# A change to a kernel

A Trainium2 kernel in raw Bass. Each change is traced through the code before it is run; then its result is given, and at the end why.

## The inputs

From the reference program:

~~~python
D_MODEL = 1024
BATCH = 1
SEQ = 256
DEPTH = 2
GRID_W = 64
CTX_LEN = 256
N_MIXERS = 2
N_HYENA = (DEPTH + N_MIXERS - 1) // N_MIXERS
N_MLSTM = DEPTH // N_MIXERS
N_SUB = 3
N_MOD = 3 * N_SUB
D_FF = 2816
NORM_EPS = 1e-6
POS_BASE = 10000.0
HY_ORDER = 2
HY_SHORT = 3
HY_EMB = 33
HY_BANDS = (HY_EMB - 1) // 2
HY_FILT_HIDDEN = 64
HY_DECAY_SLOW = -math.log(1e-2) / 1.5
HY_DECAY_FAST = -math.log(1e-2) / 0.3
ML_INNER = 2 * D_MODEL
ML_HEADS = 4
ML_HEAD_DIM = ML_INNER // ML_HEADS
ML_QKV_BLOCK = 4
ML_CONV = 3
ML_CHUNK = 64
ML_NORM_EPS = 1e-5
ML_FGATE_BIAS_LO = 3.0
ML_FGATE_BIAS_HI = 6.0
kernel_name = 'hyena_mlstm_macaron_dit'
~~~

The reference program's inputs, by name, type and shape:

~~~text
x: float32 [1, 256, 1024]
c: float32 [1, 1024]
ctx: float32 [1, 256, 1024]
c_ctx: float32 [1024]
ada_w: float32 [2, 1024, 9216]
ada_b: float32 [2, 9216]
norm_g: float32 [2, 3, 1024]
final_g: float32 [1024]
ffn_w_in: float32 [2, 2, 1024, 5632]
ffn_w_out: float32 [2, 2, 2816, 1024]
hy_w_in: float32 [1, 1024, 3072]
hy_b_in: float32 [1, 3072]
hy_conv_w: float32 [1, 3, 3072]
hy_conv_b: float32 [1, 3072]
hy_f_w1: float32 [1, 33, 64]
hy_f_b1: float32 [1, 64]
hy_f_w2: float32 [1, 64, 64]
hy_f_b2: float32 [1, 64]
hy_f_w3: float32 [1, 64, 4096]
hy_f_b3: float32 [1, 4096]
hy_f_freq: float32 [1, 2, 64]
hy_log_decay: float32 [1, 2, 2, 1024]
hy_skip: float32 [1, 2, 1024]
hy_w_out: float32 [1, 1024, 1024]
hy_b_out: float32 [1, 1024]
ml_w_up: float32 [1, 1024, 4096]
ml_conv_w: float32 [1, 3, 2048]
ml_conv_b: float32 [1, 2048]
ml_w_q: float32 [1, 512, 4, 4]
ml_w_k: float32 [1, 512, 4, 4]
ml_w_v: float32 [1, 512, 4, 4]
ml_w_gate: float32 [1, 6144, 16]
ml_b_gate: float32 [1, 16]
ml_norm_g: float32 [1, 2048]
ml_skip: float32 [1, 2048]
ml_w_down: float32 [1, 2048, 1024]
~~~

## The kernel

This version passes the check below. Parts that the changes do not touch are left out, as marked.

~~~python
import math
from contextlib import ExitStack
import numpy as np
import concourse.bass as bass
from concourse import mybir
F32 = mybir.dt.float32
F32R = mybir.dt.float32r
ALU = mybir.AluOpType
ACT = mybir.ActivationFunctionType
P = 128
D = 1024
KT = D // P
CTX = 256
LAT = 256
TOK = CTX + LAT
# ... lines 16 to 20 left out
BLK = 2048
# ... lines 22 to 24 left out
HT = DH // P
IT = INNER // P
FILT = 64
EMB = 33
BANDS = (EMB - 1) // 2
NSUB = 6
# ... lines 31 to 37 stand in the diff
N_BLOCKS = 172
def column_places():
    at, n = {}, 0
    for name, k in (("norm_g", 48), ("final_g", 8), ("hy_b_in", 24), ("hy_conv_w", 72), ("hy_conv_b", 24),
                    ("hy_skip", 16), ("hy_b_out", 8), ("ml_conv_w", 48), ("ml_conv_b", 16), ("ml_norm_g", 16),
                    ("ml_skip", 16), ("ada_b", 144), ("cond", 16), ("f_freq", 2), ("f_b1", 1), ("f_b2", 1),
                    ("b_gate", 4), ("mean_w", 1), ("eps_norm", 1), ("eps_ml", 1), ("eps_filt", 1),
# ... lines 45 to 48 left out
def build(nc, dram):
    at, n_vec = column_places()
    with ExitStack() as ctx:
# ... lines 52 to 59 left out
        def sem(name):
            return ctx.enter_context(nc.semaphore(name))
        h = fixed("h", [P, KT, TOK])
        act_at = place[0]
        act_hi = fixed("act_hi", [P, KT, TOK], F32R)
        act_lo = fixed("act_lo", [P, KT, TOK], F32R)
        w_raw = fixed("w_raw", [P, 2, BLK])
        w_hi_at = place[0]
        w_hi = fixed("w_hi", [P, 2, BLK], F32R)
        w_lo_at = place[0]
        w_lo = fixed("w_lo", [P, 2, BLK], F32R)
# ... lines 71 to 73 left out
        scratch = fixed("scratch", [P, 24, TOK])
# ... lines 75 to 81 left out
        coef_a = fixed("coef_a", [P, NSUB, KT, 2])
        coef_g = fixed("coef_g", [P, NSUB, KT, 2])
        ident = fixed("ident", [P, P])
        ones = fixed("ones", [P, P])
        cols4 = fixed("cols4", [P, 2, 4])
        cond_pad = fixed("cond_pad", [P, KT, 32])
        rnorm = fixed("rnorm", [P, 2, KT])
        assert place[0] <= nc.sbuf_usable_end, place[0] - nc.sbuf_usable_end
        def col(name, i=0, n=1):
            return vec[:, at[name] + i:at[name] + i + n]
        hidden = scratch
        silu_g = over("silu_g", [P, 2, TOK], tmp_at)
# ... lines 94 to 96 left out
        ada_prod = over("ada_prod", [P, D], scr_at + FT * TOK * 4)
        nrm = scr_at + 32768
        tn = over("tn", [P, 4, TOK], nrm)
        sq = over("sq", [P, 2, TOK], nrm + 8192)
        diag = over("diag", [P, 4, P], nrm + 12288)
        sq_sum = over("sq_sum", [P, TOK], nrm + 14336)
# ... lines 103 to 106 left out
        pos = over("pos", [P, KT, LAT], scr_at + 32768)
# ... lines 108 to 110 left out
        hsq = over("hsq", [P, 3, 2, TOK], act_at + 12288)
# ... lines 112 to 123 left out
        gb = over("gb", [P, KT, 2], tmp_at + 6144)
# ... lines 125 to 129 left out
        score = over("score", [P, HEADS, 2, TOK], scr_at)
        xs = over("xs", [P, IT, LAT], scr_at + 16384)
        xc_head = over("xc_head", [P, HT, TOK], scr_at + 32768)
        q_head = over("q_head", [P, HT, LAT], scr_at + 40960)
        xc = over("xc", [P, 2, TOK], scr_at + 45056)
        bd = over("bd", [P, 2, HT, 3, P], ada_at)
        zs = over("zs", [P, IT, LAT], scr_at + 32768)
        row_i = over("row_i", [P, 2, TOK], tmp_at)
        row_f = over("row_f", [P, 2, TOK], tmp_at + 4096)
        row_c = over("row_c", [P, 2, TOK], ada_at)
        row_d = over("row_d", [P, 2, TOK], ada_at + 4096)
        row_e = over("row_e", [P, 2, TOK], ada_at + 8192)
        row_g = over("row_g", [P, 2, TOK], ada_at + 12288)
        gsum = over("gsum", [P, TOK], ada_at + 12288)
        mask = over("mask", [P, 2, P], ada_at + 14336)
        pd = [over("pd0", [P, 2, TOK], tmp_at), over("pd1", [P, 2, TOK], ada_at + 4096)]
        w_comb = over("w_comb", [P, IT, 2, 16], tmp_at + 4160)
        ht = [over(f"ht{j}", [P, KT, TOK], act_at + 16384 * j)[:, :, 0:CTX] for j in range(2)]
# ... lines 148 to 150 left out
        out_sb = over("out_sb", [P, KT, LAT], scr_at)
        ps = ctx.enter_context(nc.psum_tensor("ps", [P, 8, 512], F32))
        s_const, s_tok, s_pos = sem("const_loaded"), sem("tokens_loaded"), sem("pos_loaded")
        s_mlp, s_fdft = sem("mlp_loaded"), sem("filter_dft_loaded")
        s_w3 = [sem(f"w3_loaded{u}") for u in range(4)]
        s_decay = [sem(f"decay_loaded{u}") for u in range(4)]
        s_dft, s_bdt, s_mask, s_out = sem("dft_loaded"), sem("gate_w_loaded"), sem("mask_loaded"), sem("out_stored")
        w_loaded = [sem("w_loaded0"), sem("w_loaded1")]
        w_hi_done, w_lo_done, w_used = sem("w_hi_done"), sem("w_lo_done"), sem("w_used")
        ada_loaded = [sem(f"ada_loaded{s}") for s in range(5)]
        ada_used, ada_evac, ada_cols, ada_mods = sem("ada_used"), sem("ada_evac"), sem("ada_cols"), sem("ada_mods")
        cond_zero, cond_ready = sem("cond_zero"), sem("cond_ready")
        cond_loaded, cond_rows = sem("cond_rows_loaded"), sem("cond_rows_ready")
        adaw_loaded = [sem("adaw_loaded0"), sem("adaw_loaded1")]
        adaw_used, scales_ready, gates_ready = sem("adaw_used"), sem("scales_ready"), sem("gates_ready")
        h_ready, sq_ready, ss_done, std_ready = sem("h_ready"), sem("sq_ready"), sem("ss_done"), sem("std_ready")
# ... lines 167 to 172 stand in the diff
        f_pe, f_act, f_dve = sem("filter_pe"), sem("filter_act"), sem("filter_dve")
        pad_zero, pad_ready, conv_step = sem("pad_zero"), sem("pad_ready"), sem("conv_step")
        t_done, t_evac, fwd_done, fwd_evac = sem("t_done"), sem("t_evac"), sem("fwd_done"), sem("fwd_evac")
        pw_done, inv_done, z_done, hy_step = sem("pw_done"), sem("inv_done"), sem("z_done"), sem("hy_step")
        comb_step = sem("comb_step")
        kd_ready, kd_done, k_folded, odd_ready = sem("kd_ready"), sem("kd_done"), sem("k_folded"), sem("odd_ready")
        masked = sem("masked")
        bd_loaded = [sem("bd_loaded0"), sem("bd_loaded1")]
        xm_ready, xc_step, xc_ready, xs_done = sem("xm_ready"), sem("xc_step"), sem("xc_ready"), sem("xs_done")
        m_done, m_evac, q_done, q_evac = sem("m_done"), sem("m_evac"), sem("q_done"), sem("q_evac")
        v_done, v_evac, gates_out = sem("v_done"), sem("v_evac"), sem("gates_out")
        sc_done, sc_evac, z_evac = sem("sc_done"), sem("sc_evac"), sem("z_evac")
        sel_done, row_act, row_dve = sem("sel_done"), sem("row_act"), sem("row_dve")
        rcol_done, rcol_ready, bc_done, a_dve, a_exp = (
            sem("rcol_done"), sem("rcol_ready"), sem("bc_done"), sem("a_dve"), sem("a_exp"))
        pt_done, pt_evac, pv_done, pv_evac, stat_done = (
            sem("pt_done"), sem("pt_evac"), sem("pv_done"), sem("pv_evac"), sem("stat_done"))
        hn_norm = sem("hn_norm")
        hn_std, hn_ready, hnt_done, ym_step, ym_ready = (
            sem("hn_std"), sem("hn_ready"), sem("hnt_done"), sem("ym_step"), sem("ym_ready"))
        out_ready = sem("out_ready")
        IN_BEFORE = [0, 11, 15, 26, 37, 45]
# ... lines 195 to 202 stand in the diff
            ("zero", "gsum0", "gsum1", "i0", "f0", "i1", "f1", "abs", "lf", "cum0", "cum1", "cum2", "cum3", "g",
             "max0", "max1", "max2", "max3", "m"))}
        PE_F = {s: i + 1 for i, s in enumerate(
            ["mlp0", "mlp1", "taps0_0", "taps0_1",
             "taps1_0", "im0", "re0", "taps1_1", "sums0",
# ... lines 208 to 216 left out
        DVE_F = {s: i + 1 for i, s in enumerate(
            ["ones_row"] + [f"arg{g}_{k}" for g in range(2) for k in range(7)]
            + ["taps0_0", "taps0_1", "diff0", "sum0", "half0", "all0", "im0",
               "taps1_0", "re0", "taps1_1", "diff1", "sum1", "half1", "all1", "im1",
               "taps2_0", "re1", "taps2_1", "diff2", "sum2", "half2", "all2", "im2",
               "taps3_0", "re2", "taps3_1", "hadd0", "diff3", "sum3", "hadd1", "hadd2", "hsum", "half3", "all3", "im3",
               "re3", "skip", "rstd", "folded"])}
        A_STEPS = 9
        R = slice(0, HEADS)
        block = ctx.enter_context(nc.Block())
        @block.sync
        def _(sp):
            def load_w(g, i=0):
                if g >= 2:
                    sp.wait_ge(w_lo_done, g - 1 + 2 * i)
                src = dram["w_stream"][g] if isinstance(i, int) else \
                    dram["w_stream"][bass.ds(g + 2 * i, 1)].rearrange("a p n -> (a p) n")
                sp.dma_start(w_raw[:, g % 2, :], src).then_inc(w_loaded[g % 2], 16)
# ... lines 235 to 240 left out
            def filter_unit(u):
# ... lines 242 to 245 left out
                sp.dma_start(edecay[:, u % 2].rearrange("p d c -> p (d c)"),
                             dram["log_decay"][u].to_broadcast([P, 1024])).then_inc(s_decay[u], 16)
# ... lines 248 to 250 left out
            sp.dma_start(ones[:], dram["ones"]).then_inc(s_const, 16)
            sp.dma_start(ident[:], dram["ident"]).then_inc(s_const, 16)
# ... lines 253 to 260 left out
            sp.wait_ge(w_used, G_HYOUT)
# ... lines 262 to 286 left out
            for k in (0, KT // 2):
                sp.wait_ge(out_ready, k + KT // 2)
                sp.dma_start(dram["out"][:, k:k + KT // 2], out_sb[:, k:k + KT // 2]).then_inc(s_out, 16)
            sp.wait_ge(s_out, 32)
        @block.gpsimd
        def _(pool):
# ... lines 293 to 298 left out
            pool.dma_start(cond_bc[:].rearrange("p c k -> p (c k)"),
                           dram["cond_rows"].to_broadcast([P, 2 * D])).then_inc(cond_loaded, 16)
# ... lines 301 to 309 left out
            for it in range(8):
                hd, jt = it // 2, it % 2
                now, rest = slice(CTX + jt * P, CTX + jt * P + P), slice(CTX + P, TOK)
                pool.wait_ge(sc_evac, hd + 1)
                if jt == 0:
                    pool.tensor_copy(h[:, it, P:CTX], score[:, hd, jt, rest])
# ... lines 316 to 324 left out
        def _(act):
            def split_w(g, i=0):
                if g >= N_BLOCKS:
                    return
                act.wait_ge(w_loaded[g % 2], 16 * (g // 2 + 1) + 16 * i)
                if g >= 2:
                    act.wait_ge(w_used, g - 1 + 2 * i)
                act.activation(w_hi[:, g % 2, :], w_raw[:, g % 2, :], ACT.Copy).then_inc(w_hi_done, 1)
# ... lines 333 to 347 stand in the diff
                else:
                    act.wait_ge(scales_ready, n)
                for k in range(KT):
                    act.wait_ge(tn_ready, 8 * n + k + 1)
                    for c, cd in SEQS:
                        if c.start >= cols.start:
                            last = act.activation(act_hi[:, k, c], tn[:, k % 4, c], ACT.Identity,
                                                  bias=mods[:, 24 * n + k, cd:cd + 1])
                    last.then_inc(uhi_ready, 1)
            def ffn_in(f, cols, first_out):
                g0 = G_FFN[f]
                def step(p, i=0):
                    if p > 0 or f > 0:
                        act.wait_ge(mul_done, NFI * f + p + i)
                    act.wait_ge(w_used, g0 + 2 * p + 1 + 2 * i)
                    act.activation(silu_g[:, :, cols], ps[:, 0:2, cols], ACT.Silu).then_inc(silu_done, 1)
                    split_w(g0 + 2 * p + 2, i)
                    if p == NFI - 1:
                        first_out()
                    split_w(g0 + 2 * p + 3, i)
# ... lines 368 to 371 left out
            def out_proj(o, cols, src, first_ready):
                g0, nb = OUT_BLOCKS[o], OUT_N[o]
                def split_in(b, i=0):
                    if b < 2:
                        first_ready(act, b)
                    else:
                        act.wait_ge(w_used, g0 + b - 1 + 2 * i)
# ... lines 379 to 384 left out
                def step(b, i=0):
                    split_w(g0 + b + 2, i)
# ... lines 387 to 402 left out
            act.activation(cond_pad[:, :, 0:2], col("cond", 0, 16).rearrange("p (k c) -> p k c", c=2),
                           ACT.Silu).then_inc(cond_ready, 1)
            def sine(stage):
                act.wait_ge(f_dve, DVE_F[f"arg{stage}_6"])
# ... lines 407 to 411 left out
            def windows(u, t):
                act.wait_ge(f_act, ACT_F[f"decay{u}"])
                if u > 0:
                    act.wait_ge(f_dve, DVE_F[f"taps{u - 1}_1"])
                for dr in range(2):
                    last = act.activation(window[:, dr, t], edecay[:, u % 2, dr], ACT.Exp, scale=col("neg_t", t))
                last.then_inc(f_act, 1)
# ... lines 419 to 423 left out
            def tap_squares(u):
                act.wait_ge(f_dve, DVE_F[f"taps{u}_1"])
                if u > 0:
                    act.wait_ge(f_pe, PE_F[f"sums{u - 1}"])
                act.activation(fsq[:], fk[:], ACT.Square).then_inc(f_act, 1)
            def token_squares(b):
                act.wait_ge(h_ready, 2 * b + 2)
                if b == 3:
                    act.wait_ge(f_dve, DVE_F["hadd0"])
                act.activation(hsq[:, (0, 1, 2, 1)[b]], h[:, 2 * b:2 * b + 2, :], ACT.Square).then_inc(f_act, 1)
# ... lines 434 to 475 left out
            act.activation(rnorm[:].rearrange("p o c -> p (o c)"), ps[:, 5, 16:32], ACT.Sqrt,
                           bias=col("eps_filt")).then_inc(f_act, 1)
# ... lines 478 to 482 left out
            def hy_in(j, i=0):
                for t in range(2):
# ... lines 485 to 487 left out
                    if t == 0:
                        act.wait_ge(w_used, G_HYIN + j + 1 + 2 * i)
                    if j > 0:
                        act.wait_ge(conv_step, 3 * (tile - 1) + 12 * i)
                    act.activation(pad[:, t, :, 1:257],
                                   ps[:, 2 * (j % 2) + t, :].rearrange("p (s n) -> p s n", s=2), ACT.Identity,
                                   bias=vec[:, bass.ds(at["hy_b_in"] + tile + 4 * i, 1)]).then_inc(pad_ready, 1)
# ... lines 495 to 523 left out
            for j in range(8):
                for t in range(2):
# ... lines 526 to 528 left out
                    if t == 0:
                        act.wait_ge(w_used, G_MLUP + j + 1)
# ... lines 531 to 555 left out
                if j == 7:
                    split_w(G_MLUP + 10)
# ... lines 558 to 566 left out
            def z_step(z, split=True):
                act.wait_ge(w_used, G_MLUP + 9 + z)
                src = ps[:, 0:2, LATC] if z == 0 else ps[:, 2 + z % 2, :].rearrange("p (t n) -> p t n", t=2)
                act.activation(zs[:, 2 * z:2 * z + 2, :], src, ACT.Silu).then_inc(z_evac, 1)
                if split:
                    split_w(G_MLUP + 10 + z)
# ... lines 573 to 576 left out
            act.activation(row_c[R], row_c[R], ACT.Ln, bias=col("one")[R]).then_inc(row_act, 1)
# ... lines 578 to 583 left out
            act.activation(col("warm"), col("one"), ACT.Exp)
# ... lines 585 to 588 left out
            def weights(it):
# ... lines 590 to 593 left out
                for dr in range(2):
                    c = (dr * 2 + jt) * HEADS + hd
                    act.activation(pd[it % 2][:, dr, :], ps[:, 4 + dr, :], ACT.Exp,
                                   bias=acols[:, c:c + 1]).then_inc(a_exp, 1)
# ... lines 598 to 602 left out
            def deviation(g):
                act.wait_ge(stat_done, 8 * (g + 1))
                act.activation(acols[:, 152 + 4 * g:156 + 4 * g],
                               acols[:, 64 + 8 * g:72 + 8 * g].rearrange("p (a b) -> p a b", b=2)[:, :, 1],
                               ACT.Sqrt, bias=col("eps_ml")).then_inc(hn_std, 1)
            def normalize(g):
                act.wait_ge(hn_ready, 2 * g + 2)
                for it in range(4 * g, 4 * g + 4):
                    act.wait_ge(pv_evac, it + 1)
                    hv = ht[it % 2][:, it // 2 * 2:it // 2 * 2 + 2]
                    act.activation(hv, hv, ACT.Identity, scale=acols[:, 160 + it:161 + it],
                                   bias=acols[:, 176 + it:177 + it]).then_inc(hn_norm, 1)
# ... lines 615 to 642 left out
            first, rest = out_proj(4, LATC, lambda b, i: ym[:, bass.ds(2 * b + 4 * i, 2), :],
# ... lines 644 to 647 left out
            squares(5, LATC)
            affine(5, LATC)
            split_w(G_FFN[3] + 1)
            ffn(3, 5, LATC)
        @block.vector
        def _(dve):
            def split_w(g, i=0):
                if g >= N_BLOCKS:
                    return
# ... lines 657 to 662 stand in the diff
                dve.tensor_tensor(mods[:, bass.ds(4 * q, 4), :], ps[:, 5, 0:8].rearrange("p (a b) -> p a b", b=2),
                                  b.to_broadcast([P, 4, 2]), ALU.add).then_inc(ada_mods, 1)
            def ada_tile(c, i=0, per=4):
                s = c % 2
                dve.wait_ge(adaw_loaded[s], 16 * (c // 2 + 1) + 8 * per * i)
                if c > 0:
# ... lines 669 to 674 left out
            def biased(t, n):
                m = mods[:, t:t + n, :]
                b = col("ada_b", t, n).rearrange("p (a b) -> p a b", b=1).to_broadcast([P, n, 2])
                return dve.tensor_tensor(m, m, b, ALU.add)
            def scales(n):
# ... lines 680 to 685 left out
                g = col("norm_g", 8 * n, 8).rearrange("p (a b) -> p a b", b=1).to_broadcast([P, KT, 2])
                dve.scalar_tensor_tensor(coef_a[:, n], mods[:, 24 * n + 8:24 * n + 16, :], 1.0, g,
                                         ALU.add, ALU.mult).then_inc(coef_a_ready, 1)
            def gates(n):
                dve.wait_ge(adaw_used, 2 * (24 * n + 24 - ADA_FIRST))
                biased(24 * n + 16, 8).then_inc(gates_ready, 1)
                dve.wait_ge(gates_ready, n + 1)
# ... lines 693 to 699 stand in the diff
                w = (cols.stop - cols.start) // P
# ... lines 701 to 712 stand in the diff
                    dve.wait_ge(uhi_ready, 8 * n + k + 1)
                    if n == 0 and k == 4:
                        dve.wait_ge(f_pe, PE_F["sums3"])
                    for c, cd in SEQS:
                        if c.start >= cols.start:
                            last = dve.scalar_tensor_tensor(act_lo[:, k, c], tn[:, k % 4, c],
                                                            mods[:, 24 * n + k, cd:cd + 1],
                                                            act_hi[:, k, c].bitcast(F32), ALU.add, ALU.subtract)
# ... lines 721 to 735 stand in the diff
                if not final:
                    lo(KT - 1)
# ... lines 738 to 744 stand in the diff
                g0 = G_FFN[f]
                def step(p, i=0, ada=False):
                    split_w(g0 + 2 * p + 2, i)
                    if p == NFI - 1:
                        first_out()
# ... lines 750 to 753 left out
                    dve.wait_ge(w_used, g0 + 2 * p + 2 + 2 * i)
                    dve.tensor_tensor(hidden[:, bass.ds(2 * p + 2 * i, 2), cols], silu_g[:, :, cols],
                                      ps[:, 2:4, cols], ALU.mult).then_inc(mul_done, 1)
                    split_w(g0 + 2 * p + 3, i)
# ... lines 758 to 770 left out
            def out_proj(o, cols):
                g0, nb = OUT_BLOCKS[o], OUT_N[o]
                def split_in(b, src, i=0):
                    dve.wait_ge(in_hi, IN_BEFORE[o] + b + 1 + 2 * i)
                    s = 2 * (b % 2)
                    dve.tensor_tensor(act_lo[:, s:s + 2, cols], src(b, i), act_hi[:, s:s + 2, cols].bitcast(F32),
                                      ALU.subtract).then_inc(in_lo, 1)
                if o == 1:
                    src = lambda b, i: hyp[:, 2 * b:2 * b + 2, :]
                elif o == 4:
# ... lines 781 to 783 left out
                def step(b, i=0):
                    split_w(g0 + b + 2, i)
# ... lines 786 to 790 left out
                def rest(c0=None):
# ... lines 792 to 805 left out
                        gates(o)
                    dve.wait_ge(coef_g_ready, o + 1)
                    for m in range(KT):
                        dve.wait_ge(y_done, 8 * o + m + 1)
                        for c, cd in SEQS:
# ... lines 811 to 820 stand in the diff
                if n_ada:
                    dve.wait_ge(cond_rows, 1)
                ffn_in(f, cols, first, c0, n_ada)
                rest(c0 + 4 * NFI if n_ada == NFI else None)
            dve.memset(cond_pad[:], 0.0).then_inc(cond_zero, 1)
# ... lines 826 to 834 left out
            for stage in range(2):
                n = DVE_F[f"arg{stage}_0"] - 1
                dve.wait_ge(f_pe, PE_F[f"mlp{stage}"])
                bias = col("f_b1" if stage == 0 else "f_b2")[0:FILT]
                dve.tensor_scalar(X, ps[0:FILT, 2, 0:256], bias, col("f_freq", stage)[0:FILT],
# ... lines 840 to 843 left out
                dve.tensor_scalar(N, N, magic, None, ALU.subtract).then_inc(f_dve, 1)
# ... lines 845 to 852 left out
            def taps(u, t):
# ... lines 854 to 856 left out
                dve.scalar_tensor_tensor(fk[:, 1, t], ps[:, 2 * t + 1, :], col("tap_mask", t), window[:, 1, t],
                                         ALU.mult, ALU.mult).then_inc(f_dve, 1)
            def sum_diff(u):
                dve.wait_ge(f_dve, DVE_F[f"taps{u}_1"])
                if u > 0:
                    dve.wait_ge(f_pe, PE_F[f"re{u - 1}"])
                dve.tensor_tensor(fsd[:, 1], fk[:, 0], fk[:, 1], ALU.subtract).then_inc(f_dve, 1)
                dve.tensor_tensor(fsd[:, 0], fk[:, 0], fk[:, 1], ALU.add).then_inc(f_dve, 1)
            def spectrum_out(u, part):
# ... lines 866 to 869 left out
                dve.tensor_tensor(k[:, 1], even, k[:, 1], ALU.subtract).then_inc(f_dve, 1)
            def add_taps(u):
                dve.wait_ge(f_act, ACT_F[f"squares{u}"])
                dve.tensor_tensor(fsq[:, 0], fsq[:, 0], fsq[:, 1], ALU.add).then_inc(f_dve, 1)
                dve.wait_ge(f_dve, DVE_F[f"half{u}"])
                dve.tensor_tensor(fsq[:, 0, 0], fsq[:, 0, 0], fsq[:, 0, 1], ALU.add).then_inc(f_dve, 1)
            def add_token_squares(b):
                dve.wait_ge(f_act, ACT_F[f"hsq{b}"])
                if b > 1:
                    dve.wait_ge(f_dve, DVE_F[f"hadd{b - 2}"])
# ... lines 880 to 882 left out
            for u in range(3):
# ... lines 884 to 888 left out
                if u == 2:
                    dve.wait_ge(s_tok, 16)
                    dve.wait_ge(s_pos, 16)
                    for m in range(KT):
                        dve.tensor_tensor(h[:, m, LATC], h[:, m, LATC], pos[:, m, :], ALU.add).then_inc(h_ready, 1)
# ... lines 894 to 900 left out
            dve.wait_ge(f_dve, DVE_F["hadd2"])
            dve.tensor_tensor(sq_sum[:], hsq[:, 0, 0], hsq[:, 0, 1], ALU.add).then_inc(f_dve, 1)
# ... lines 903 to 905 left out
            split_w(0)
            rms_diag(0, ALLC)
# ... lines 908 to 910 left out
            scaled(0, ALLC)
            split_w(1)
            dve.wait_ge(f_act, ACT_F["std"])
            rn = rnorm[:].rearrange("p o c -> p (o c)")
            dve.tensor_tensor(col("hy_skip", 0, 16), col("hy_skip", 0, 16), rn, ALU.mult).then_inc(f_dve, 1)
            dve.reciprocal(rn, rn).then_inc(f_dve, 1)
            dve.wait_ge(f_dve, DVE_F["rstd"])
            for first in (at["hy_conv_w"], at["hy_conv_w"] + 24, at["hy_conv_w"] + 48, at["hy_conv_b"]):
                w = vec[:, first + 8:first + 24]
                last = dve.tensor_tensor(w, w, rn, ALU.mult)
            last.then_inc(f_dve, 1)
            ffn(0, 0, ALLC, c0=0, n_ada=NFI)
            norm(1, ALLC)
            split_w(G_HYIN + 1)
# ... lines 925 to 943 left out
            def own(ins):
                steps[0] += 1
                ins.then_inc(hy_step, 1)
            dve.wait_ge(f_dve, DVE_F["folded"])
            dve.wait_ge(u_ready, 16)
            for u in range(4):
                c = col("hy_skip", 4 * u, 4).rearrange("p (t a) -> p t a", a=1)
                dve.tensor_tensor(kdiag[:, u], ident[:].rearrange("p (a c) -> p a c", a=1).to_broadcast([P, 4, P]),
                                  c.to_broadcast([P, 4, P]), ALU.mult).then_inc(kd_ready, 1)
# ... lines 953 to 963 left out
            for m in range(KT):
                for c, cd in SEQS:
                    ins = dve.tensor_scalar(h[:, m, c], h[:, m, c], gb[:, m, cd:cd + 1], None, ALU.add)
# ... lines 967 to 973 left out
            def butterfly(st):
# ... lines 975 to 978 left out
                dve.tensor_tensor(z[:, :, 1], ps[:, 0:2, :], z[:, :, 1], ALU.subtract).then_inc(fwd_evac, 1)
# ... lines 980 to 1022 left out
            for kind in range(3):
                w = w4[:, kind].rearrange("p t (j a) -> p t j a", a=1).to_broadcast([P, IT, 4, 16])
                ins = dve.tensor_tensor(wg4[:, kind], wg4[:, kind], w, ALU.mult)
            ins.then_inc(comb_step, 1)
            dve.wait_ge(comb_step, 1)
            for kind in range(3):
                ins = dve.tensor_tensor(wg4[:, kind, :, 0:2], wg4[:, kind, :, 0:2], wg4[:, kind, :, 2:4], ALU.add)
            ins.then_inc(comb_step, 1)
            dve.wait_ge(comb_step, 2)
            for kind in range(3):
                ins = dve.tensor_tensor(wg4[:, kind, :, 0], wg4[:, kind, :, 0], wg4[:, kind, :, 1], ALU.add)
            ins.then_inc(comb_step, 1)
# ... lines 1035 to 1072 left out
            dve.scalar_tensor_tensor(row_f[R], row_f[R], 0.0, row_c[R], ALU.min, ALU.subtract).then_inc(row_dve, 1)
# ... lines 1074 to 1091 left out
            dve.tensor_tensor(row_g[R], row_i[R], row_d[R], ALU.subtract).then_inc(row_dve, 1)
# ... lines 1093 to 1115 left out
            def gate_heads(g, halves):
                dve.wait_ge(z_evac, 8)
                for half in halves:
                    c0 = 8 * g + 4 * half
                    for ct in range(c0, c0 + 4):
                        dve.wait_ge(hnt_done, (ct | 1) + 1)
                        dve.scalar_tensor_tensor(ym[:, ct, :], ps[:, 2 + ct // 2 % 4, ct % 2 * 256:ct % 2 * 256 + 256],
                                                 col("ml_norm_g", ct), xs[:, ct, :], ALU.mult, ALU.add).then_inc(ym_step, 1)
                    dve.wait_ge(ym_step, c0 + 4)
                    dve.tensor_tensor(ym[:, c0:c0 + 4], ym[:, c0:c0 + 4], zs[:, c0:c0 + 4], ALU.mult).then_inc(ym_ready, 1)
            for it in range(8):
# ... lines 1127 to 1137 left out
                dve.scalar_tensor_tensor(p[:, 1, 0:CTX], p[:, 1, 0:CTX], 1.0, score[:, hd, jt, 0:CTX], ALU.min, ALU.mult,
                                         accum_out=qn[:, 1:2]).then_inc(a_dve, 1)
                dve.scalar_tensor_tensor(p[:, 1, LATC], p[:, 1, LATC], 1.0, h[:, it, 0:CTX], ALU.min, ALU.mult,
# ... lines 1141 to 1153 left out
                if it < 3:
                    split_w(G_MLUP + 15 + it)
# ... lines 1156 to 1163 left out
            first, rest = out_proj(4, LATC)
# ... lines 1165 to 1168 left out
            norm(5, LATC)
            split_w(G_FFN[3] + 1)
            ffn(3, 5, LATC)
            norm(6, LATC, final=True)
        @block.tensor
        def _(pe):
            def keep_warm(bank, n):
                for _ in range(n):
                    mm = pe.matmul(ps[0:32, bank, 0:256], cond_pad[:, 0, :],
                                   cond_pad[:].rearrange("p k c -> p (k c)"), start=True, stop=True)
                return mm
# ... lines 1180 to 1184 left out
            def in_block(g, i, bank, cols, norm_n=None, frees=False):
                pe.wait_ge(w_lo_done, g + 1 + 2 * i)
                s = g % 2
                wh = w_hi[:, s, :].rearrange("p (k c) -> p k c", c=256)
                wl = w_lo[:, s, :].rearrange("p (k c) -> p k c", c=256)
                for k in range(KT):
                    if norm_n is not None and k < 2:
                        c = [slice(t * P, t * P + P) for t in range(2)]
# ... lines 1193 to 1201 left out
                        continue
                    if norm_n is not None:
                        pe.wait_ge(u_ready, 8 * norm_n + k + 1)
                    for t in range(2):
                        c = slice(t * P, t * P + P)
                        mm = product(ps[:, bank + t, cols], (wh[:, k, c], wl[:, k, c]),
                                     (act_hi[:, k, cols], act_lo[:, k, cols]), k == 0, k == KT - 1)
                    if frees and k in (1, 3):
                        mm.then_inc(in_free, 1)
                mm.then_inc(w_used, 1)
# ... lines 1212 to 1223 left out
            def ada_turn(q):
                pe.wait_ge(ada_evac, q + 1)
                if not isinstance(q, int) or q > 0:
                    pe.wait_ge(ada_mods, q)
                for t in range(4):
                    mm = pe.matmul(ps[:, 5, 2 * t:2 * t + 2], ada_part[:, t * P:t * P + P], col("cond_sel", 0, 2),
# ... lines 1230 to 1256 stand in the diff
                    if p > 0:
                        pe.wait_ge(silu_done, NFI * f + p + i)
                    in_block(g0 + 2 * p, i, 0, cols, n if p == 0 else None)
                    if p > 0:
                        pe.wait_ge(mul_done, NFI * f + p + i)
                    elif f == 0:
                        pe.wait_ge(f_dve, DVE_F["im3"])
# ... lines 1264 to 1268 left out
            def out_proj(o, cols, between=None):
# ... lines 1270 to 1273 left out
                def operands(b):
                    s, sw = b % 2, (g0 + b) % 2
                    wh = w_hi[:, sw, :].rearrange("p (k c) -> p k c", c=D)
                    wl = w_lo[:, sw, :].rearrange("p (k c) -> p k c", c=D)
                    return lambda k, m: ((wh[:, k, m * P:m * P + P], wl[:, k, m * P:m * P + P]),
                                         (act_hi[:, 2 * s + k, cols], act_lo[:, 2 * s + k, cols]))
                def step(b, i=0):
                    pe.wait_ge(w_lo_done, g0 + b + 1 + 2 * i)
                    pe.wait_ge(in_lo, IN_BEFORE[o] + b + 1 + 2 * i)
                    ops = operands(b)
                    order = range(KT)
# ... lines 1285 to 1289 left out
                    for k, m in turns:
                        if b == 0 and k == 0:
                            if o == 1 and m == 0:
                                pe.wait_ge(z_done, 8)
                            elif o == 4 and m == 6:
                                pe.wait_ge(pv_evac, 8)
                            elif o == 4 and 2 <= m <= 5:
# ... lines 1297 to 1299 left out
                            elif f is not None and m == 0:
# ... lines 1301 to 1303 left out
                    mm.then_inc(w_used, 1)
# ... lines 1305 to 1313 left out
                pe.wait_ge(w_lo_done, g0 + b + 1)
                pe.wait_ge(in_lo, IN_BEFORE[o] + b + 1)
                ops = operands(b)
                for m in range(KT):
# ... lines 1318 to 1323 left out
            keep_warm(7, 1)
# ... lines 1325 to 1327 left out
            keep_warm(7, 8)
# ... lines 1329 to 1331 left out
            def taps(u, t):
                if u == 0:
                    pe.wait_ge(f_act, ACT_F["sin1"])
                elif t == 0:
                    pe.wait_ge(f_dve, DVE_F[f"taps{u - 1}_0"])
                else:
                    pe.wait_ge(f_dve, DVE_F[f"im{u - 1}"])
# ... lines 1339 to 1343 left out
            def spectrum(u, part):
                pe.wait_ge(f_dve, DVE_F[("sum", "diff")[part] + str(u)])
# ... lines 1346 to 1350 left out
            def sums(u):
                pe.wait_ge(f_dve, DVE_F[f"all{u}"])
                for ct in range(4):
                    c = 16 + 4 * u + ct
                    mm = pe.matmul(ps[:, 5, c:c + 1], fsq[:, 0, 0, ct * P:ct * P + P], col("one"),
                                   start=True, stop=True)
                mm.then_inc(f_pe, 1)
            keep_warm(7, 8)
            taps(0, 0)
            taps(0, 1)
            for u in range(3):
# ... lines 1362 to 1365 left out
                if u < 2:
                    ada_pair(u)
                sums(u)
                ada_turn(u)
                if u > 0:
# ... lines 1371 to 1376 stand in the diff
            pe.wait_ge(s_const, 32)
            rms_rows(0, ALLC)
            ffn_in(0, 0, ALLC)
            out_proj(0, ALLC)
            def hy_in(j, i=0):
                if j >= 2:
                    pe.wait_ge(pad_ready, 2 * j - 2 + 4 * i)
                in_block(G_HYIN + j, i, 2 * (j % 2), ALLC, 1 if j == 0 else None)
            hy_in(0)
            for u in range(4):
                pe.wait_ge(kd_ready, u + 1)
                pe.matmul(ps[:, 4 + u, :], ones[:], kdiag[:, u], start=True, stop=True).then_inc(kd_done, 1)
# ... lines 1389 to 1392 left out
            def turn(st):
# ... lines 1394 to 1402 left out
                for t in range(2):
                    for ct in range(4):
                        n = slice(s * 256 + t, s * 256 + 256, 2)
                        mm = pe.transpose(ps[:, 6 + t, ct * P:ct * P + P], hyp[:, 4 * c + ct, n], ident[:])
# ... lines 1407 to 1436 left out
            out_proj(1, ALLC)
            ffn_in(1, 2, ALLC)
            out_proj(2, ALLC)
            ffn_in(2, 3, ALLC)
            out_proj(3, ALLC)
            def up(j):
                if 2 <= j <= 9:
                    pe.wait_ge(xm_ready, 2 * j - 2)
                in_block(G_MLUP + j, 0, 2 * (j % 2), ALLC if j < 8 else LATC, 4 if j == 0 else None)
# ... lines 1446 to 1462 left out
            def qkv(j):
# ... lines 1464 to 1468 left out
                for t in range(2):
# ... lines 1470 to 1473 left out
                    pe.matmul(ps[:, 4 + t, 0:LAT], bd[:, hd % 2, tile % HT, 0], xc_head[:, tile % HT, LATC],
# ... lines 1475 to 1505 left out
            def z_block(z):
                g = G_MLUP + 8 + z
                pe.wait_ge(w_lo_done, g + 1)
# ... lines 1509 to 1519 left out
                mm.then_inc(w_used, 1)
# ... lines 1521 to 1714 left out
~~~

## The check

Each version is built for the chip and then run in the instruction-level simulator with its race detector on. The run must end, and the outputs must be finite and agree with the reference within bounds. A version can fail by a data race, a semaphore race, a deadlock, NaN or inf, wrong values, a read of memory that it has not written, or a refusal by the build. The simulator fills memory that was never written with NaN and refuses most reads of bytes that still belong to an earlier tile. The race detector takes semaphore waits and drains, with what follows from them, as order. Queue order serves between TensorE's matmuls and transposes, except in the row-tile case below; on another engine it does not order a compute instruction's write after an earlier compute instruction's read, whatever the distance. It also counts as data races, when nothing orders them, two engines on one PSUM bank and 32-partition quadrant, reads included; two matmuls from different row tiles of one tiling mode into one bank and quadrant; and two Pool instructions in which different Q7 cores both read or both write the same 16 partitions, the cores being counted from each operand's start partition. A wait on an engine's compute instruction covers its earlier compute instructions. Most reads of SBUF or PSUM bytes last written under another tensor's name are refused, padding included.

## Change 1, to the kernel above

~~~diff
--- before.py
+++ after.py
@@ -31,7 +31,7 @@
 ADA_PAIRS = 4
 ADA_FIRST = 16
 ADA_TILES = 144 - ADA_FIRST
-ALLC, LATC = slice(0, TOK), slice(CTX, TOK)
+ALLC, CTXC, LATC = slice(0, TOK), slice(0, CTX), slice(CTX, TOK)
 SEQS = ((slice(0, CTX), 0), (slice(CTX, TOK), 1))
 G_FFN = [0, 49, 82, 139]
 G_HYIN, G_HYOUT, G_MLUP, G_MLDN = 33, 45, 115, 131
@@ -167,6 +167,7 @@
         rstd_ready, diag_ready, rb_ready = sem("rstd_ready"), sem("diag_ready"), sem("rb_ready")
         tn_ready, uhi_ready, u_ready = sem("tn_ready"), sem("uhi_ready"), sem("u_ready")
         sq_added, in_free = sem("sq_added"), sem("in_free")
+        h_half, sq_half, diag_half, rb_half_ready = sem("h_half"), sem("sq_half"), sem("diag_half"), sem("rb_half_ready")
         coef_a_ready, coef_g_ready = sem("coef_a_ready"), sem("coef_g_ready")
         silu_done, mul_done = sem("silu_done"), sem("mul_done")
         in_hi, in_lo, y_done = sem("in_hi"), sem("in_lo"), sem("y_done")
@@ -195,8 +196,14 @@
         OUT_BLOCKS = [G_FFN[0] + 22, G_HYOUT, G_FFN[1] + 22, G_FFN[2] + 22, G_MLDN, G_FFN[3] + 22]
         OUT_N = [NFO, 4, NFO, NFO, 8, NFO]
         NORM_BLOCKS = [0] + [g + n for g, n in zip(OUT_BLOCKS, OUT_N)]
-        def rb_bank(n):
-            return 6 if n else 4
+        def rb_half(n, c):
+            if 0 < n < 5:
+                return ps[:, 5 if c == CTXC else 6, 0:256]
+            return ps[:, 6 if n else 4, c]
+        def ss_col(n, t, w):
+            return ps[:, t:t + w, 0] if n else ps[:, 0, t:t + w]
+        def sq_tile(m):
+            return sq[:, m % 2] if m < 4 else tn[:, m - 4]
         def inv_bank(st):
             return 0 if st == 7 else 4
         ROW = {s: i + 1 for i, s in enumerate(
@@ -333,15 +340,21 @@
             def squares(n, cols):
                 act.activation(col("warm"), col("one"), ACT.Sqrt)
                 for m in range(KT):
+                    if 2 <= m < 4:
+                        act.wait_ge(sq_added, 3 * (n - 1) + 1)
+                    if m == KT - 1 and cols == ALLC:
+                        act.wait_ge(h_half, n)
+                        act.activation(sq_tile(m)[:, CTXC], h[:, m, CTXC], ACT.Square).then_inc(sq_half, 1)
+                        act.wait_ge(h_ready, 8 * n + m + 1)
+                        act.activation(sq_tile(m)[:, LATC], h[:, m, LATC], ACT.Square).then_inc(sq_ready, 1)
+                        continue
                     act.wait_ge(h_ready, 8 * n + m + 1)
-                    if m >= 2:
-                        act.wait_ge(sq_added, 7 * (n - 1) + max(m - 2, 1))
-                    act.activation(sq[:, m % 2, cols], h[:, m, cols], ACT.Square).then_inc(sq_ready, 1)
+                    act.activation(sq_tile(m)[:, cols], h[:, m, cols], ACT.Square).then_inc(sq_ready, 1)
                 root(n, cols)
             def root(n, cols):
                 w = (cols.stop - cols.start) // P
                 act.wait_ge(ss_done, n + 1)
-                act.activation(cols4[:, 0, 0:w], ps[:, 0, 0:w], ACT.Sqrt, bias=col("eps_norm")).then_inc(std_ready, 1)
+                act.activation(cols4[:, 0, 0:w], ss_col(n, 0, w), ACT.Sqrt, bias=col("eps_norm")).then_inc(std_ready, 1)
             def affine(n, cols):
                 if n == 0:
                     act.wait_ge(ada_mods, 2)
@@ -657,6 +670,15 @@
                 dve.wait_ge(w_hi_done, g + 1 + 2 * i)
                 dve.tensor_tensor(w_lo[:, g % 2, :], w_raw[:, g % 2, :], w_hi[:, g % 2, :].bitcast(F32),
                                   ALU.subtract).then_inc(w_lo_done, 1)
+            def split_half(g, half):
+                if g >= N_BLOCKS:
+                    return
+                dve.wait_ge(w_hi_done, g + 1)
+                c = slice(1024 * half, 1024 * half + 1024)
+                ins = dve.tensor_tensor(w_lo[:, g % 2, c], w_raw[:, g % 2, c], w_hi[:, g % 2, c].bitcast(F32),
+                                        ALU.subtract)
+                if half == 1:
+                    ins.then_inc(w_lo_done, 1)
             def ada_bias(q):
                 dve.wait_ge(ada_cols, q + 1)
                 b = vec[:, bass.ds(at["ada_b"] + 4 * q, 4)].rearrange("p (a b) -> p a b", b=1)
@@ -693,7 +715,7 @@
                 dve.tensor_scalar(coef_g[:, n], mods[:, 24 * n + 16:24 * n + 24, :], 1.0 if n % 3 == 1 else 0.5,
                                   None, ALU.mult).then_inc(coef_g_ready, 1)
             def norm(n, cols, final=False):
-                split_w(NORM_BLOCKS[n])
+                split_half(NORM_BLOCKS[n], 1)
                 rms_diag(n, cols)
                 scaled(n, cols, final)
             def rms_diag(n, cols):
@@ -701,12 +723,14 @@
                 dve.wait_ge(std_ready, n + 1)
                 dve.reciprocal(cols4[:, 1, 0:w], cols4[:, 0, 0:w]).then_inc(rstd_ready, 1)
                 dve.wait_ge(rstd_ready, n + 1)
-                dve.tensor_tensor(diag[:, 0:w, :], ident[:].rearrange("p (a c) -> p a c", a=1).to_broadcast([P, w, P]),
-                                  cols4[:, 1, 0:w].rearrange("p (t a) -> p t a", a=1).to_broadcast([P, w, P]),
-                                  ALU.mult).then_inc(diag_ready, 1)
+                halves = [slice(0, 2), slice(2, 4)] if 0 < n < 5 else [slice(0, w)]
+                for t in halves:
+                    size = [P, t.stop - t.start, P]
+                    ins = dve.tensor_tensor(diag[:, t, :], ident[:].rearrange("p (a c) -> p a c", a=1).to_broadcast(size),
+                                            cols4[:, 1, t].rearrange("p (t a) -> p t a", a=1).to_broadcast(size), ALU.mult)
+                    ins.then_inc(diag_ready if t.stop == w else diag_half, 1)
             def scaled(n, cols, final=False):
-                dve.wait_ge(rb_ready, n + 1)
-                rb = rb_bank(n)
+                dve.wait_ge(*((rb_half_ready, n) if 0 < n < 5 else (rb_ready, n + 1)))
                 if not final:
                     dve.wait_ge(coef_a_ready, n + 1)
                 def lo(k):
@@ -721,15 +745,17 @@
                     last.then_inc(u_ready, 1)
                 for k in range(KT):
                     if final:
-                        dve.scalar_tensor_tensor(out_sb[:, k, :], h[:, k, cols], col("final_g", k), ps[:, rb, cols],
+                        dve.scalar_tensor_tensor(out_sb[:, k, :], h[:, k, cols], col("final_g", k), rb_half(n, cols),
                                                  ALU.mult, ALU.mult).then_inc(out_ready, 1)
                         continue
                     if k >= 4:
                         dve.wait_ge(u_ready, k - 3 + 8 * n)
                     for c, cd in SEQS:
                         if c.start >= cols.start:
+                            if k == 0 and c == LATC and n > 0:
+                                dve.wait_ge(rb_ready, n + 1)
                             last = dve.scalar_tensor_tensor(tn[:, k % 4, c], h[:, k, c], coef_a[:, n, k, cd:cd + 1],
-                                                            ps[:, rb, c], ALU.mult, ALU.mult)
+                                                            rb_half(n, c), ALU.mult, ALU.mult)
                     last.then_inc(tn_ready, 1)
                     if k > 0:
                         lo(k - 1)
@@ -738,7 +764,7 @@
             def add_squares(n, m, cols):
                 dve.wait_ge(sq_ready, 8 * (n - 1) + m + 1)
                 if m > 1:
-                    dve.wait_ge(sq_added, 7 * (n - 1) + m - 1)
+                    dve.wait_ge(sq_added, 3 * (n - 1) + m - 1)
                 dve.tensor_tensor(sq_sum[:, cols], sq[:, 0, cols] if m == 1 else sq_sum[:, cols],
                                   sq[:, m % 2, cols], ALU.add).then_inc(sq_added, 1)
             def ffn_in(f, cols, first_out, c0=0, n_ada=0):
@@ -811,10 +837,13 @@
                             if c.start >= cols.start:
                                 last = dve.scalar_tensor_tensor(h[:, m, c], ps[:, m, c], coef_g[:, o, m, cd:cd + 1],
                                                                 h[:, m, c], ALU.mult, ALU.add)
+                                if m == KT - 1 and c == CTXC:
+                                    last.then_inc(h_half, 1)
                         last.then_inc(h_ready, 1)
-                        if m >= 2:
+                        if m == 0:
+                            split_half(NORM_BLOCKS[o + 1], 0)
+                        if 2 <= m < 5:
                             add_squares(o + 1, m - 1, cols)
-                    add_squares(o + 1, KT - 1, cols)
                 return first, rest
             def ffn(f, n, cols, c0=0, n_ada=0):
                 first, rest = out_proj(n, cols)
@@ -1230,27 +1259,38 @@
                                    start=True, stop=True)
                 mm.then_inc(ada_cols, 1)
             def square_sums(n, cols):
-                if n == 0:
-                    pe.wait_ge(f_dve, DVE_F["hsum"])
-                else:
-                    pe.wait_ge(sq_added, 7 * (n - 1) + KT - 1)
                 for t in range((cols.stop - cols.start) // P):
                     c = slice(cols.start + t * P, cols.start + t * P + P)
-                    mm = pe.matmul(ps[:, 0, t:t + 1], sq_sum[:, c], col("mean_w"), start=True, stop=True)
+                    mm = pe.matmul(ss_col(n, t, 1), sq_sum[:, c], col("mean_w"), start=True, stop=n == 0)
+                if n == 0:
+                    mm.then_inc(ss_done, 1)
+                    return
+                mm.then_inc(w_used, 1)
+                for m in range(4, KT):
+                    for t in range((cols.stop - cols.start) // P):
+                        if m == KT - 1 and t == 0 and cols == ALLC:
+                            pe.wait_ge(sq_half, n)
+                        elif t == (2 if m == KT - 1 and cols == ALLC else 0):
+                            pe.wait_ge(sq_ready, 8 * (n - 1) + m + 1)
+                        c = slice(cols.start + t * P, cols.start + t * P + P)
+                        mm = pe.matmul(ss_col(n, t, 1), sq_tile(m)[:, c], col("mean_w"), start=False, stop=m == KT - 1)
                 mm.then_inc(ss_done, 1)
             def rms_rows(n, cols):
+                w = (cols.stop - cols.start) // P
+                if 0 < n < 5:
+                    pe.wait_ge(diag_half, n)
+                    pe.matmul(rb_half(n, CTXC), ones[:], diag[:, 0:2, :], start=True, stop=True).then_inc(rb_half_ready, 1)
+                    pe.wait_ge(diag_ready, n + 1)
+                    pe.matmul(rb_half(n, LATC), ones[:], diag[:, 2:4, :], start=True, stop=True).then_inc(rb_ready, 1)
+                    return
                 pe.wait_ge(diag_ready, n + 1)
-                w = (cols.stop - cols.start) // P
-                pe.matmul(ps[:, rb_bank(n), cols], ones[:], diag[:, 0:w, :], start=True, stop=True).then_inc(rb_ready, 1)
+                pe.matmul(rb_half(n, cols), ones[:], diag[:, 0:w, :], start=True, stop=True).then_inc(rb_ready, 1)
             def chain(n, cols):
-                pe.wait_ge(h_ready, 8 * n + 6)
-                keep_warm(5, 3).then_inc(w_used, 1)
-                pe.wait_ge(h_ready, 8 * n + 8)
-                keep_warm(7, 3)
+                pe.wait_ge(sq_added, 3 * n)
                 square_sums(n, cols)
-                keep_warm(7, 5)
+                keep_warm(7, 2)
                 rms_rows(n, cols)
-                keep_warm(7, 3)
+                keep_warm(7, 2)
             def ffn_in(f, n, cols):
                 g0 = G_FFN[f]
                 def step(p, i=0):
@@ -1371,6 +1411,7 @@
                     ada_pair(u + 1)
             spectrum(3, 1)
             spectrum(3, 0)
+            pe.wait_ge(f_dve, DVE_F["hsum"])
             square_sums(0, ALLC)
             sums(3)
             ada_turn(3)
~~~

### Trace

1. Inventory of the diff.
 - `CTXC` slice added. Four semaphores added: `h_half`, `sq_half`, `diag_half`, `rb_half_ready`.
 - `rb_half`: for n 1..4, banks 5 and 6, columns 0:256. `ss_col`: banks 0..3, column 0, for n > 0. `sq_tile`: `sq` for m < 4, `tn[:, m-4]` otherwise.
 - ACT `squares` and `root`: new waits, split last tile, new sum source.
 - DVE: `split_half`, `norm`, `rms_diag` in halves, `scaled` waits, `add_squares` base 3, `rest` changes.
 - PE: `square_sums` accumulates five matmuls per column; `rms_rows` in halves; `chain` shorter; the `hsum` wait moves to the call.

2. Semaphore bases. `rest` calls `add_squares` at m = 2, 3, 4, giving squares 1, 2, 3: three increments per norm. For n=1 the waits are `sq_added` 1 before square 2 and 2 before square 3. For n=6 they are 16 and 17. `chain` waits 3n, so 3 at n=1 and 18 at n=6, matching 3(n-1)+3. `sq_ready` gets seven increments for m=0..6 and one for m=7 (the first half goes to `sq_half`), so 8 per norm stands. `h_half` and `sq_half` rise only with ALLC, norms 1 to 4, and their waits use n. In `rest` with LATC, `c.start >= cols.start` drops CTXC, so norms 5 and 6 neither raise nor await them.

3. Diagonal counts. ALLC gives w=4: `slice(0,2)` stops at 2 and raises `diag_half`; `slice(2,4)` raises `diag_ready`. For n=0 the single slice stops at 4, and for n=5 at 2, both raising `diag_ready`. `rb_ready` is raised once per norm in either branch, `rb_half_ready` once for n=1..4. Waits n and n+1 agree.

4. Does `sq` get overwritten too early? Square 2 writes `sq[0]` and square 3 `sq[1]`; both wait for `sq_added` 3(n-1)+1, the addition that read both old tiles. Addition 2 reads slot 0 only, so square 3 into slot 1 is free to run beside it. Squares 4..7 use four distinct `tn` tiles and need no reuse wait within the norm.

5. What lies under `tn` when ACT writes it? `tn` starts at scr_at+32768, the bytes of `hidden` tiles 16..19. These are operands of out-projection blocks 8 and 9. ACT reads them before `in_hi`; DVE waits `in_hi`, reads them, and only later raises `h_ready`, which ACT awaits. The same chain covers `hyp` and `ym` wherever they lie. The prior norm's ACT reads of `tn` reach the new ACT write through `uhi_ready`, DVE, then `h_ready`, so queue order is not needed. PE reads the bytes under the name `tn`, written by ACT for exactly the columns in `cols`.

6. DVE later rewrites `tn[0]` in `scaled`. PE's reads precede `ss_done`, ACT waits that in `root`, and DVE waits `std_ready`. Ordered.

7. PSUM banks 0..3 in `square_sums`. The last addition comes in DVE's loop trip m=4, after bank reads 0..4. PE waits `sq_added` 3n and then writes banks 0..3 while DVE reads 5..7. No shared bank. Between `square_sums` and `rms_rows`, `keep_warm(7, 2)` writes bank 7; PE has by then waited the final `sq_ready`, which ACT raised after `h_ready` 8n+8, after DVE's read of bank 7.

8. Does the accumulation survive interleaving? The Trainium skill's page on PSUM says a `first_mm` clears the bits of its whole bank over the quadrants written. Each t has its own bank, so the four `start=True` matmuls do not clear one another, and m=4..7 add with `start=False`. For n=0 the four columns share bank 0, but each is a single matmul, where clearing bits leaves data alone. Sum of tiles 0..3 comes from `sq_sum`, tiles 4..7 from PE: eight tiles in all, each times `mean_w`.

9. `root` reads `ps[:, 0:4, 0]`, shape [P,4], on ACT, a legal PSUM reader. PE's next writes to banks 0 and 1 come in `in_block`, after `rms_rows` has waited for a diagonal derived from `std_ready`.

10. Bank 5 is the new home of the CTX half. Could PE overwrite it while DVE is scaling? The earlier y read of bank 5 precedes `diag_half` on DVE. After `rms_rows` come `keep_warm` on bank 7 and the first `in_block`, into banks 0 and 1; its k=7 trip waits `u_ready` 8n+8, raised after every `tn` tile was formed. Any later `ada_turn`, `kd` or `qkv` matmul into bank 5 follows on PE. PE writes bank 6 while DVE reads bank 5; DVE awaits `rb_ready` before touching bank 6.

11. `split_half(…, 0)` at m=0 waits `w_hi_done` g+1. Could ACT be behind in `squares`? ACT's `squares`, `root` and `affine` hold no split, and `split_w(G_FFN[3] + 1)` follows `affine(5)`, so block 139 must be split before `squares(5)`. Its split needs `w_used` g-1, block g-2, before the last projection block. The tail of ACT's `out_proj` is left out; `step` with `split_w(g0 + b + 2)` reaches g at b=nb-2. For o=5, g=172 returns at once. No cycle appears.

12. `w_lo` slot reuse: `w_hi_done` g+1 implies ACT saw `w_used` g-1, so PE has left block g-2's slot. `w_lo_done` rises only on half 1, whose completion covers half 0; SP reloads `w_raw` only after it. Both halves cover columns 0:2048.

13. The removed `keep_warm(5,3).then_inc(w_used,1)` has its substitute in `mm.then_inc(w_used, 1)`, once per n > 0, after the last block's matmuls. n=0 returns first. Counts are unchanged. The old place needed ACT squares too, through DVE's additions, so no new dependence arises.

14. The n=0 path keeps `hsum`, now awaited directly before the call. Shapes: [P,256] output against `diag[:, 0:2, :]`, 256 elements; `rb_half(5, LATC)` is bank 6, columns 256:512, both written and read.

15. The riskiest new access is ACT's square into `tn[:, m-4]` over old `hidden` bytes; it closes with `act.wait_ge(h_ready, 8 * n + m + 1)` and the `in_hi` chain behind it. The left-out ACT tail of `out_proj` is the remaining uncertainty. No fault was found, so the forecast is a pass.

Verdict before the run: it passes the check (chance of passing: 88 in 100).

### Result

The version passed the check. It also gave the right result on a Trainium2 chip.

## Why change 1 passed

A near version failed with a data race:

~~~text
PsumBankConflict: PSUM bank conflict (core 0): PE WRITE(ps) and the earlier Activation READ(ps) both use PSUM bank 3, partitions 0-31, and nothing orders them: the earlier instruction is Activation instruction #44 and engine PE is only synchronized with Activation instructions through #41.
Prior Instruction I-490 : ACT Activation wait:S[filter_pe]>=20 out=[dt.float32@kst_89_set+7680:[[8192, 128], [1, 512]]] in=[dt.float32@ps_set+1536:[[4096, 128], [1, 512]], 0, 1, 0] func=ActivationFunctionType.Copy  update:S[filter_act]++1
[cut]
~~~

From that version to this one:

~~~diff
--- before.py
+++ after.py
@@ -201,4 +201,6 @@
                 return ps[:, 5 if c == CTXC else 6, 0:256]
             return ps[:, 6 if n else 4, c]
+        def ss_col(n, t, w):
+            return ps[:, t:t + w, 0] if n else ps[:, 0, t:t + w]
         def sq_tile(m):
             return sq[:, m % 2] if m < 4 else tn[:, m - 4]
@@ -353,5 +355,5 @@
                 w = (cols.stop - cols.start) // P
                 act.wait_ge(ss_done, n + 1)
-                act.activation(cols4[:, 0, 0:w], ps[:, 0:w, 0], ACT.Sqrt, bias=col("eps_norm")).then_inc(std_ready, 1)
+                act.activation(cols4[:, 0, 0:w], ss_col(n, 0, w), ACT.Sqrt, bias=col("eps_norm")).then_inc(std_ready, 1)
             def affine(n, cols):
                 if n == 0:
@@ -1260,5 +1262,5 @@
                 for t in range((cols.stop - cols.start) // P):
                     c = slice(cols.start + t * P, cols.start + t * P + P)
-                    mm = pe.matmul(ps[:, t, 0:1], sq_sum[:, c], col("mean_w"), start=True, stop=n == 0)
+                    mm = pe.matmul(ss_col(n, t, 1), sq_sum[:, c], col("mean_w"), start=True, stop=n == 0)
                 if n == 0:
                     mm.then_inc(ss_done, 1)
@@ -1272,5 +1274,5 @@
                             pe.wait_ge(sq_ready, 8 * (n - 1) + m + 1)
                         c = slice(cols.start + t * P, cols.start + t * P + P)
-                        mm = pe.matmul(ps[:, t, 0:1], sq_tile(m)[:, c], col("mean_w"), start=False, stop=m == KT - 1)
+                        mm = pe.matmul(ss_col(n, t, 1), sq_tile(m)[:, c], col("mean_w"), start=False, stop=m == KT - 1)
                 mm.then_inc(ss_done, 1)
             def rms_rows(n, cols):
~~~

The easiest place to break is norm 0, whose mean-square sums run while the filter phase still uses PSUM. For n = 0, `ss_col` gives `ps[:, 0, t:t + w]`, so all four columns stay in bank 0; only n > 0 spreads them over banks 0 to 3.

The near version wrote `ps[:, t, 0:1]` for every n. At n = 0, t = 3 that is bank 3. The message names an ACT Copy reading `ps_set+1536`, 512 wide: 1536 / 512 = 3, bank 3. That read is Activation instruction #44, while PE was synchronized with ACT only through #41. The PE instruction is not named; it is likely the t = 3 matmul. `pe.wait_ge(f_dve, DVE_F["hsum"])` does not cover that reader: `hsum` stands before `im3` and `re3` in `DVE_F`, and `ffn_in` waits for `im3` before using banks 2 and 3 at f = 0. Bank 0 was already the target before the change. Its full chain of earlier readers lies partly in left-out lines.

The deciding rule comes from the check and the message: two engines on one bank and quadrant need an order, whichever columns they touch. The PSUM page of the Trainium skill states the same hazard for trn2.

For n > 0 each group has its own bank, so no `start=True` clears another group's bits before the `start=False` matmuls.

The trace in hindsight. The forecast was right. 

Step 8 came nearest: it separated n = 0 in bank 0 from the one-bank-per-column layout of n > 0. It tested only the accumulation bits. Steps 8 and 14 never asked who still reads banks 1 to 3 during `square_sums(0, ALLC)`, which is the risk that the near run exposed. Step 7 checked bank readers only for the later norms, against DVE.

Step 11 rested partly on the left-out ACT tail of `out_proj`; the pass settles in the simulator that no deadlock arises there. The new `tn` squares of step 5 also ran without a race report.

To carry over. When a helper shared by several phases moves its PSUM output to more banks, check each phase's first call for readers of the newly touched banks that its existing waits do not cover, besides checking the accumulation flags.
